# A change to a kernel

A Trainium2 kernel in raw Bass. Each change is traced through the code before it is run; then its result is given, and at the end why.

## The inputs

From the reference program:

~~~python
D_MODEL = 1024
BATCH = 1
SEQ = 256
DEPTH = 2
HEAD_DIM = 64
N_MIX_HEADS = D_MODEL // HEAD_DIM
CONV_WIDTH = D_MODEL // 4
CONV_GROUPS = CONV_WIDTH // HEAD_DIM
RET_HEADS = (N_MIX_HEADS - CONV_GROUPS) // 2
MOBA_HEADS = N_MIX_HEADS - CONV_GROUPS - RET_HEADS
RET_WIDTH = RET_HEADS * HEAD_DIM
MOBA_WIDTH = MOBA_HEADS * HEAD_DIM
IN_COLS = 4 * RET_WIDTH + 3 * MOBA_WIDTH + 3 * CONV_WIDTH
CONV_K = 3
RET_CHUNK = 128
MOBA_BLOCK = 256
MOBA_TOPK = 3
MOBA_Q_CHUNK = 16
REL_BUCKETS = 32
REL_MAX_DIST = 128
ROPE_BASE = 10000.0
D_FF = 256 * ((8 * D_MODEL // 3 + 255) // 256)
DN_ALPHA = (2.0 * DEPTH) ** 0.25
DN_BETA = (8.0 * DEPTH) ** -0.25
LN_EPS = 1e-5
F32 = jnp.float32
CTX_LEN = 256
GRID_W = 64
N_Q_HEADS = 8
N_KV_HEADS = 2
GQA_GROUP = N_Q_HEADS // N_KV_HEADS
Q_WIDTH = N_Q_HEADS * HEAD_DIM
KV_WIDTH = N_KV_HEADS * HEAD_DIM
CONV_WIDTH_2 = D_MODEL - Q_WIDTH
CONV_KERNEL = 31
IN_COLS_2 = Q_WIDTH + 2 * KV_WIDTH + 2 * CONV_WIDTH_2
Q_BLOCK = 128
def setup_inputs(seed=0):
    out = dict(first_inputs(seed))
    for name, value in second_inputs(seed + 1).items():
        if name != "x":
            out[name + "_2"] = value
    return out
def setup_inputs(seed=0):
    import zlib
    import numpy as np
    out = dict(_drawn_inputs(seed))
    spreads = {}
    factors = {'rel_bias': 3.522,
     'q_gain_2': 8.0,
     'k_gain_2': 8.0,
     'conv_b_2': 3.861,
     'ln_g_2': 4.602,
     'ln_b_2': 5.14,
     'beta_attn_2': 5.265,
     'beta_conv_2': 5.383,
     'final_g_2': 2.825}
    for name, (base, spread) in spreads.items():
        noise = np.random.default_rng([zlib.crc32(name.encode()), seed]).standard_normal(out[name].shape)
        drawn = base * np.exp(spread * noise) if base else spread * noise
        out[name] = __import__('jax').numpy.asarray(drawn.astype(out[name].dtype))
    for name, factor in factors.items():
        out[name] = (out[name] * factor).astype(out[name].dtype)
    return out
~~~

## The kernel

This version passes the check below. Parts that the changes do not touch are left out, as marked.

~~~python
from collections import namedtuple
from contextlib import ExitStack
import concourse.bass as bass
import numpy as np
from concourse import mybir
F32 = mybir.dt.float32
I32 = mybir.dt.int32
U32 = mybir.dt.uint32
ALU = mybir.AluOpType
ACT = mybir.ActivationFunctionType
AX = mybir.AxisListType.X
P = 128
D = 1024
S = 256
# ... lines 15 to 17 left out
HD = 64
# ... lines 19 to 28 left out
QW, KVW = QH * HD, KVH * HD
CW2, TAPS2 = 512, 31
# ... lines 31 to 34 left out
EH, EK, TOPK = 8, 128, 16
# ... lines 36 to 62 left out
MODS_N, MODP, MODW = 6, 4, D // 4
MOD_SETUP, MOD_BESIDE = 2, 6
# ... lines 65 to 68 left out
C_ID, C_FLIP, C_IOTA = 0, P, 2 * P
# ... lines 70 to 72 left out
PER_LAYER = ("inputs_loaded rows_loaded late_rows_loaded stored groups_done dve_step silu_ready gates_loaded stat_ready "
             "root_ready norm_ready xT_ready cols_ready proj_ready conv_in_ready rot_ready qkT_ready max_ready probs_ready "
# ... lines 75 to 81 left out
        self.n, self.at = 0, {}
    def mark(self, *name):
        self.n += 1
        self.at[name] = self.n
        return 1
    def of(self, *name):
        return self.at[name]
class Banks:
    def __init__(self, pe, banks):
        self.pe, self.banks, self.i, self.read_out = pe, banks, 0, {}
    def take(self, sem, value):
        b = self.banks[self.i % len(self.banks)]
        self.i += 1
        self.hold(b, sem, value)
        return b
# ... lines 97 to 100 left out
        self.banks, self.i = [x for x in self.in_turn() if x != b], 0
    def put_back(self, b):
        self.banks, self.i = [b] + self.in_turn(), 0
# ... lines 104 to 121 left out
def program(nc, A, out):
    with ExitStack() as ctx:
# ... lines 124 to 135 left out
        small_loaded = sem("small_loaded")
# ... lines 137 to 140 left out
        mod_read = sem("mod_read")
# ... lines 142 to 156 left out
        layers = [layer_signals(l) for l in range(L)]
# ... lines 158 to 162 left out
        rel_dram = nc.dram_tensor("rel_dram", (MOBA_H, 2 * S - 1), F32, kind="Internal")
# ... lines 164 to 166 left out
        C = sbuf("C", [P, C_END])
        ident = C[:, C_ID:C_ID + P]
# ... lines 169 to 185 left out
        G = sbuf("G", [P, MOBA_H * 3 * P])
        RAW = sbuf("RAW", [3 * FT + 6, P])
        SC = DOT[:].rearrange("p t n -> p (t n)").rearrange("p (k m) -> p k m", k=DK)
        XF = X[:].rearrange("p t d -> p (t d)")
        MODB = XF[0:1, 0:D]
        MODS = XF[:, D:D + 2 * MODW].rearrange("p (i n) -> p i n", i=2)
# ... lines 192 to 198 left out
        PS = ctx.enter_context(nc.psum_tensor("PS", [P, 8, 512], F32))
# ... lines 200 to 215 left out
        def transposes(pe, s, banks, groups, name, src, n_k, sem_, base, width=P):
            for j in range(0, n_k, 2):
                b = banks.take(sem_, base + j // 2 + 1)
                for k in range(j, min(j + 2, n_k)):
                    for t in range(TT):
                        o = ((k - j) * TT + t) * P
                        ins = nc.tensor.transpose(PS[:, b, o:o + P], src(t, k), ident)
                ins.then_inc(s.groups_done, groups.mark(name, j // 2))
                groups.at[name, j // 2, "bank"] = b
        def matmul_rows(pe, b, cols, lhs, rhs, n_k, start=True, stop=True):
            for k in range(n_k):
                ins = nc.tensor.matmul(PS[:, b, cols[0]:cols[1]], lhs(k), rhs(k),
# ... lines 228 to 243 left out
        def mod_rows(engine, l, who):
            engine.dma_start(MODR, mod_dram[l][who:who + 1, 0:2 * D].rearrange("o (k p) -> (o k) p", p=P)).then_inc(small_loaded, 16)
        def small_load(sp, l, who):
            mod_rows(sp, l, who)
            small_rows(sp, l)
        def small_rows(sp, l):
            sp.dma_start(COLR[0:TAPS2, :], A["conv_w_2"][l]).then_inc(small_loaded, 16)
            for i, name in enumerate(("conv_b_2", "beta_attn_2", "beta_conv_2")):
                sp.dma_start(COLR[TAPS2 + i:TAPS2 + i + 1, :], A[name].rearrange("(o l) n -> l o n", o=1)[l]).then_inc(small_loaded, 16)
            for i, name in enumerate(("q_gain_2", "k_gain_2")):
                sp.dma_start(GAIN[:, i, :], A[name].rearrange("(o l) n -> l o n", o=1)[l].to_broadcast([P, HD])).then_inc(gains_loaded, 16)
            for i, name in enumerate(("ln_g_2", "ln_b_2")):
                sp.dma_start(LNR[:, i, :], A[name].rearrange("(o l) n -> l o n", o=1)[l].to_broadcast([P, CW2])).then_inc(gains_loaded, 16)
# ... lines 257 to 259 left out
        def pair_slot(n):
# ... lines 261 to 263 left out
            i, half = {SLOT_W0B: (0, 1), SLOT_W1B: (1, 1), SLOT_W0A: (0, 0), SLOT_W1A: (1, 0),
                       SLOT_W2A: (2, 0), SLOT_W2B: (2, 1), SLOT_W3A: (3, 0), SLOT_W3B: (3, 1)}[slot]
            return W[:, i, half * 2 * D:(half + 1) * 2 * D]
# ... lines 267 to 290 left out
        def mod_half(g):
            s0 = {LOWER: 0, UPPER: 2}[MOD_HOME[g]]
            return W[:, s0:s0 + 2, :].rearrange("p s n -> p (s n)").rearrange("p (j k n) -> p j k n", j=MODP, k=DK)
# ... lines 294 to 299 left out
        def mod_bias_row(g):
            return BC["ROW"][2][0:1, :] if g == MOD_SETUP - 1 else MODB
        def mod_src(g):
            l, i = divmod(g, MODS_N)
            n = P * D * D // P
            return A["w_mod_2"][l, i * n:(i + 1) * n].rearrange("(p j k n) -> p j k n", p=P, j=MODP, k=DK)
        def mod_load_piece(sp, g, j):
            sp.dma_start(mod_piece(g, j), mod_src(g)[:, j]).then_inc(mod_landed(g), 16)
        def mod_load(sp, g):
            if MOD_HOME[g] in PIECES:
                for j in range(MODP):
# ... lines 311 to 316 left out
        def mod_pe(pe, s, banks, groups, g):
            pe.wait_ge(mod_landed(g), 16 * sum(MODP if MOD_HOME[i] in PIECES else 1 for i in range(g + 1) if mod_landed(i) is mod_landed(g)))
            pe.wait_ge(mod_bias_loaded, 16 * max(g + 1, MOD_SETUP))
            b = banks.take(mod_read, g + 1)
            for k in range(DK + 1):
                for j in range(MODP):
# ... lines 323 to 331 left out
        def mod_act(act, s, groups, g):
# ... lines 333 to 335 left out
            nc.scalar.copy(MODS[:, g % 2, :], PS[:, groups.at["mod", g, "bank"], 0:MODW]).then_inc(mod_read, 1)
            act.wait_ge(mod_read, g + 1)
            l, i = divmod(g, MODS_N)
            for who in range(2):
                act.dma_start(mod_dram[l, who, i * D:(i + 1) * D].rearrange("(j n) -> j n", j=MODP), MODS[who:P:32, g % 2, :]
                              ).then_inc(mod_stored[g % 2], 16)
        def mod_stored_to(engine, g):
            engine.wait_ge(mod_stored[0], 32 * (g // 2 + 1))
            if g:
                engine.wait_ge(mod_stored[1], 32 * ((g + 1) // 2))
        GAIN = G[:, 0:2 * HD].rearrange("p (i d) -> p i d", i=2)
        MODR = G[0:16, 2 * HD:2 * HD + P]
        COLR = G[0:TAPS2 + 3, 2 * HD + P:2 * HD + P + CW2]
        LNR = G[:, 2 * HD + P + CW2:2 * HD + P + 3 * CW2].rearrange("p (i n) -> p i n", i=2)
        def stream_buffers(ph, latent):
# ... lines 351 to 367 left out
            B["COLC"] = sbuf("COLC", [P, CW2 // P, TAPS2 + 3], at=ph)
            B["MODC"] = sbuf("MODC", [P, 16], at=ph)
# ... lines 370 to 384 left out
                B["EARLY"] = [AR[:, 2 * D:4 * D], G[:, 0:2 * D], B["PROJ2"][:, 0:2 * D], KV[:, 0:2 * D]]
            B["TI"] = sbuf("TI", [P, 2 * EH, TOPK], U32, at=ph)
            B["TF"] = sbuf("TF", [P, 2 * EH, TOPK], at=ph)
            B["BV"] = sbuf("BV", [P, EH, TOPK], at=ph)
            B["BJ"] = sbuf("BJ", [P, EH, TOPK], U32, at=ph)
            B["J"] = sbuf("J", [P, 2, PICKS], U32, at=ph)
            B["JF"] = sbuf("JF", [P, 2, PICKS], at=ph)
            B["EI"] = sbuf("EI", [P, 2 + TT, PICKS], at=ph)
            return B
        HEADS = [[(0, 2), (2, 4), (4, 8)], [(0, 4), (4, 8)]]
        HEADS2 = [[(0, 1), (1, 2), (2, 4), (4, 6), (6, 8)], [(0, 2), (2, 4), (4, 6), (6, 8)]]
        def heads_up_to(heads, t, h):
            return sum(len(heads[i]) for i in range(t)) + sum(h0 < h for h0, _ in heads[t])
        CAT_ORDER = [("O", 0), ("Y", 0), ("Y", 1), ("O", 1)]
# ... lines 399 to 405 stand in the diff
            nc.tensor.transpose(PS[:, b, 136:152], MODR, ident[0:16, 0:16]).then_inc(s.groups_done, groups.mark("cols"))
            groups.at["cols", "bank"] = b
        def stream_pe_turn(pe, s, banks, groups, B, t):
            pe.wait_ge(s.norm_ready, t + 1)
            for j in range(2):
                b = banks.take(s.xT_ready, t * 2 + j + 1)
                for k in range(4):
                    o = (4 * j + k) * P
                    ins = nc.tensor.transpose(PS[:, b, k * P:(k + 1) * P], CT_tok(B)[:, t, o:o + P], ident)
                ins.then_inc(s.groups_done, groups.mark("xT", t, j))
                groups.at["xT", t, j, "bank"] = b
        PROJ2_ORDER = [(c, t) for t in range(TT) for c in range(2)]
        TURNS2 = {0: 0, 1: 1}
        def stream_pe_in(pe, s, banks, groups, B, beside=None, first=0, turned=0):
            for i, (c, t) in enumerate(PROJ2_ORDER):
# ... lines 421 to 427 left out
                b = banks.take(s.proj_ready, i + 1)
# ... lines 429 to 431 left out
            for j in range(8):
# ... lines 433 to 435 left out
                b = banks.take(s.conv_in_ready, j + 1)
# ... lines 437 to 444 left out
        def context_mixer_pe(pe, s, banks, groups, B, beside):
# ... lines 446 to 449 left out
            for i in range(n + 3):
                if i < n:
                    t, h = divmod(i, QH)
                    q0 = HD * (h % 2)
                    b = banks.take(s.probs_ready, i + 1)
# ... lines 455 to 467 left out
                if i == CONV_STEP:
                    pe.wait_ge(s.conv_ready, 2)
                    banks.put_back(5)
                    for t in range(TT):
                        b = banks.take(s.conv_read, t + 1)
                        for j in range(CW2 // P):
                            ins = nc.tensor.transpose(PS[:, b, j * P:(j + 1) * P], B["U"][:, j, t * P:(t + 1) * P], ident)
                        ins.then_inc(s.groups_done, groups.mark("convT", t))
                        groups.at["convT", t, "bank"] = b
                if 2 <= i < n + 2:
                    j = i - 2
                    pe.wait_ge(s.probs_ready, j + 1)
                    b = banks.take(s.probsT_ready, j + 1)
                    for kb in range(nb):
                        ins = nc.tensor.transpose(PS[:, b, kb * P:(kb + 1) * P], B["PR"][:, j % 2, kb * P:(kb + 1) * P], ident)
# ... lines 483 to 497 left out
            for t in range(TT):
                for c in range(2):
                    if t == 0:
                        weights_in(pe, s, 4 + c, 1)
                    b = banks.take(s.y_read, t * 2 + c + 1)
# ... lines 503 to 506 left out
            for g in range(2):
                b = banks.take(s.keysT_ready, g + 1)
                for h in range(4):
                    o = (g * 4 + h) * P
                    ins = nc.tensor.transpose(PS[:, b, h * P:(h + 1) * P], B["KEYS"][:, o:o + P], ident)
# ... lines 512 to 516 left out
            for t in range(TT):
                for c in range(2):
                    b = banks.take(s.mix_read, t * 2 + c + 1)
# ... lines 520 to 528 left out
        def peer_pe(pe, s, banks, groups, B, heads, first=0):
            def turn_h(t):
                pe.wait_ge(s.h_ready, t + 1)
                for j in range(2):
                    b = banks.take(s.xT_ready, 4 + t * 2 + j + 1)
                    for k in range(4):
                        o = (4 * j + k) * P
                        ins = nc.tensor.transpose(PS[:, b, k * P:(k + 1) * P], H[:, t, o:o + P], ident)
                    ins.then_inc(s.groups_done, groups.mark("hT", t, j))
                    groups.at["hT", t, j, "bank"] = b
            def queries(t, u, within=None):
# ... lines 540 to 542 left out
                b = banks.take(s.picksT_ready, heads_up_to(heads, t, h1))
# ... lines 544 to 553 left out
            def scores(t, u):
# ... lines 555 to 559 left out
                bs = [banks.take(s.score_read, 2 * (n - 1) + c + 1) for c in range(2)]
# ... lines 561 to 569 left out
        def latent_mixer_pe(pe, s, banks, groups, B, first):
            nb = 2 * S // P
            turn_h, queries, key_scores = peer_pe(pe, s, banks, groups, B, HEADS2, first)
            def score(i):
                t, h = divmod(i, QH)
                q0 = HD * (h % 2)
                b = banks.take(s.probs_ready, i + 1)
# ... lines 577 to 588 left out
            def turn_probs(j):
                pe.wait_ge(s.probs_ready, j + 1)
                b = banks.take(s.probsT_ready, j + 1)
                for kb in range(nb):
                    ins = nc.tensor.transpose(PS[:, b, kb * P:(kb + 1) * P], B["PR"][:, j % 2, kb * P:(kb + 1) * P], ident)
# ... lines 594 to 607 left out
            def turn_conv(t):
                b = banks.take(s.conv_read, t + 1)
                for j in range(CW2 // P):
                    ins = nc.tensor.transpose(PS[:, b, j * P:(j + 1) * P], B["U"][:, j, t * P:(t + 1) * P], ident)
                ins.then_inc(s.groups_done, groups.mark("convT", t))
                groups.at["convT", t, "bank"] = b
            def turn_branch(name, t):
                b = banks.take(s.catT_ready, CAT_ORDER.index((name, t)) + 1)
                for k in range(4):
                    ins = nc.tensor.transpose(PS[:, b, k * P:(k + 1) * P], B[name][:, t, k * P:(k + 1) * P], ident)
                ins.then_inc(s.groups_done, groups.mark("catT", name, t))
                groups.at["catT", name, t, "bank"] = b
            def product(name, t, c, sem, value):
# ... lines 621 to 624 left out
                b = banks.take(sem, value)
# ... lines 626 to 661 left out
            for g in range(2):
                b = banks.take(s.keysT_ready, g + 1)
                for h in range(4):
                    o = (g * 4 + h) * P
                    ins = nc.tensor.transpose(PS[:, b, h * P:(h + 1) * P], B["KEYS"][:, o:o + P], ident)
# ... lines 667 to 704 left out
        def stream_sp(sp, s, groups, B, l, who, beside=None, first=0, left=False, before=None):
# ... lines 706 to 719 left out
            else:
                before()
                gates()
                if left:
                    sp.wait_ge(left_used, LEFT)
                    sp.dma_start(cs_dram[L - 1], H[:, 0, :]).then_inc(s.stored, 16)
# ... lines 726 to 737 left out
        def stream_act_turn(act, s, groups, B, t):
            act.wait_ge(s.cols_ready, 1)
            for j in range(2):
                act.wait_ge(s.groups_done, groups.of("xT", t, j))
                for k in range(4 * j, 4 * j + 4):
                    ins = nc.scalar.activation(XT[:, k, t * P:(t + 1) * P], PS[:, groups.at["xT", t, j, "bank"], k % 4 * P:(k % 4 + 1) * P],
                                               ACT.Identity, bias=B["MODC"][:, k:k + 1], scale=B["MODC"][:, 8 + k:9 + k])
# ... lines 745 to 753 left out
        def stream_act_in(act, s, groups, B, nk, beside=None, left=False, turned=0, rooted=0):
# ... lines 755 to 779 left out
        def context_mixer_act(act, s, groups, B, beside):
            bank = bank_for(act, s, groups)
            n, nk = TT * QH, S
            def columns_in(name, k0, beta):
                for j in range(2):
                    b = bank(name, j)
                    for k in range(2 * j, 2 * j + 2):
                        ins = nc.scalar.activation(CT[:, k0 + k, :], PS[:, b, (k % 2) * S:(k % 2 + 1) * S], ACT.Copy,
                                                   scale=B["COLC"][:, k, beta:beta + 1])
                    ins.then_inc(s.catT_ready, 1)
            for i in range(n + 2):
                if i - 1 in MOD_STEPS:
                    beside(1 + MOD_STEPS.index(i - 1))
                if i == CONV_STEP - 1:
                    act.wait_ge(s.groups_done, groups.of("conv"))
                    nc.scalar.activation(B["U"][:, 3, :], PS[:, 5, 0:S], ACT.Identity, bias=B["COLC"][:, 3, TAPS2:TAPS2 + 1]).then_inc(s.conv_ready, 1)
# ... lines 796 to 835 left out
        def peer_act(act, s, groups, B, heads):
# ... lines 837 to 847 left out
            def scores_in(t, u):
                h0, h1 = heads[t][u]
                for c in range(2):
                    b = bank("ps", t, u, c)
                    dst = B["SC"][t].rearrange("p (h c k) -> p h c k", c=2, k=EK)[:, h0:h1, c, :]
                    nc.scalar.copy(dst, PS[:, b, 0:(h1 - h0) * P].rearrange("p (h k) -> p h k", h=h1 - h0)).then_inc(s.score_read, 1)
# ... lines 854 to 858 left out
        def latent_mixer_act(act, s, groups, B, left):
# ... lines 860 to 889 left out
            nc.scalar.activation(B["U"][:, 3, :], PS[:, 5, 0:S], ACT.Identity, bias=B["COLC"][:, 3, TAPS2:TAPS2 + 1]).then_inc(s.conv_ready, 1)
# ... lines 891 to 905 left out
            if left:
                act.wait_ge(s.stored, 16)
# ... lines 908 to 960 left out
        def stream_pool(pool, s, groups, B, left=False):
# ... lines 962 to 969 left out
            pool.wait_ge(s.cols_ready, 1)
            for k in range(TAPS2):
                if k in (0, 16):
                    pool.wait_ge(s.groups_done, groups.of(*{0: ("xT", TT - 1, 1), 16: ("u", 7)}[k]))
                nc.gpsimd.tensor_scalar(diag(k), ident, B["COLC"][:, 3, k:k + 1], None, ALU.mult).then_inc(s.diag_ready, 1)
# ... lines 975 to 1001 left out
        def stream_dve_cols(dve, s, groups, B):
            dve.wait_ge(s.groups_done, groups.of("cols"))
            b = groups.at["cols", "bank"]
            nc.vector.tensor_copy(B["MODC"][:, 0:8], PS[:, b, 136:144])
            nc.vector.tensor_scalar(B["MODC"][:, 8:16], PS[:, b, 144:152], 1.0, None, ALU.add)
            nc.vector.tensor_copy(B["COLC"][:].rearrange("p j n -> p (j n)"), PS[:, b, 0:136]).then_inc(s.cols_ready, 1)
        def stream_dve_head(dve, s, norms, groups, B, SRC, t):
            stream_dve_stat(dve, norms, SRC, t)
            if t == 0:
                stream_dve_cols(dve, s, groups, B)
            stream_dve_norm(dve, s, norms, B, SRC, t)
        def stream_dve_in(dve, s, link, norms, groups, B, SRC, l, latent, stage, left=False, turned=0):
# ... lines 1014 to 1027 left out
            dve.wait_ge(gains_loaded, 16 * 4 * (stage + 1))
# ... lines 1029 to 1042 left out
            if latent:
                cos, sin = angles(C_COS2), angles(C_SIN2)
                for a, b in ((0, 8), (8, 10)):
                    src = B["PROJ"][:, :, a * HD:b * HD].rearrange("p t (h d) -> p t h d", h=b - a)
                    q1, q2 = src[:, :, :, 0:32], src[:, :, :, 32:64]
# ... lines 1048 to 1051 left out
                    for half, (f1, f2, op) in enumerate(((cb, sb_, ALU.subtract), (sb_, cb, ALU.add))):
                        nc.vector.tensor_tensor(t1, q1, f1, ALU.mult)
                        link(nc.vector.tensor_tensor(t2, q2, f2, ALU.mult))
                        if a == 0:
                            dst = [B["QR"][:, :, 0:QW].rearrange("p t (h d) -> p t h d", h=n)[:, :, :, half * 32:half * 32 + 32]]
                        else:
                            dst = [kdst[:, :, :, c, half * 32:half * 32 + 32] for c in range(2)]
                        for d in dst:
# ... lines 1060 to 1067 left out
            link(nc.vector.tensor_copy(B["V"][:, v0:v0 + TT, :], B["PROJ"][:, :, QW + KVW:QKV2]))
# ... lines 1069 to 1071 left out
                link(nc.vector.tensor_copy(B["V"][:, 0:TT, :], B["VC"][:].rearrange("p l t n -> p l (t n)")[:, bass.ds(l, 1), :].rearrange("p o n -> p (o n)").rearrange("p (t n) -> p t n", t=TT)))
# ... lines 1073 to 1077 left out
        def taps_for(s, link, B):
            def tap_step(k):
                for j in range(3):
                    tap = B["COLC"][:, j, k:k + 1]
                    if k == 0:
                        ins = nc.vector.tensor_scalar(B["U"][:, j, :], B["PAD"][:, j, 0:S], tap, B["COLC"][:, j, TAPS2:TAPS2 + 1], ALU.mult, ALU.add)
# ... lines 1084 to 1090 left out
        def context_mixer_dve(dve, s, link, norms, groups, B, SRC):
# ... lines 1092 to 1094 left out
            def conv_norm(step):
# ... lines 1096 to 1106 left out
                else:
                    dve.wait_ge(s.conv_read, TT)
                    link(nc.vector.tensor_tensor(B["Y"], B["Y"], LNR[:, 0:1, :].to_broadcast([P, TT, CW2]), ALU.mult))
                    nc.vector.tensor_tensor(B["Y"], B["Y"], LNR[:, 1:2, :].to_broadcast([P, TT, CW2]), ALU.add).then_inc(s.act_in_ready, 1)
# ... lines 1111 to 1119 left out
            statistic(sum_squares(lambda t: B["Y"][:, t, :], CW2))
# ... lines 1121 to 1136 left out
            for t in range(TT):
                dve.wait_ge(s.y_read, 2 * t + 2)
                for c in range(2):
                    dve.wait_ge(s.groups_done, groups.of("mix", c, t))
                    cols = slice(c * 512, (c + 1) * 512)
                    nc.vector.scalar_tensor_tensor(H[:, t, cols], PS[:, groups.at["mix", c, t, "bank"], :], o_scale[:, t:t + 1],
                                                   H[:, t, cols], ALU.mult, ALU.add).then_inc(s.mix_read, 1)
# ... lines 1144 to 1150 left out
        def latent_mixer_dve(dve, s, link, norms, groups, B, SRC):
# ... lines 1152 to 1167 left out
            def squares(src, i, at):
                width = src.shape[-1]
                return nc.vector.tensor_tensor_reduce(PROD[:, 0:width], src, src, 1.0, 0.0, ALU.mult, ALU.add, st[:, i % 2, at:at + 1])
# ... lines 1171 to 1178 left out
            def add_product(name, t, c, scale):
                dve.wait_ge(s.groups_done, groups.of("product", name, t, c))
                dve.wait_ge(s.y_read, 2 * t + c + 1)
                cols = slice(c * 512, (c + 1) * 512)
                nc.vector.scalar_tensor_tensor(H[:, t, cols], PS[:, groups.at["product", name, t, c, "bank"], :], scale,
                                               H[:, t, cols], ALU.mult, ALU.add).then_inc(s.mix_read, 1)
# ... lines 1185 to 1244 left out
        def search_for(dve, s, link, B, heads, latent, silus):
            def best(vals, idx, src, these):
                for rnd in range(2):
                    o = slice(8 * rnd, 8 * rnd + 8)
                    for g in these:
                        ins = nc.vector.max(vals[:, g, o], src[:, g, :])
                    link(ins)
                    for g in these:
                        ins = nc.vector.max_index(idx[:, g, o], vals[:, g, o], src[:, g, :])
                    link(ins)
                    if rnd == 0:
                        for g in these:
                            ins = nc.vector.match_replace(src[:, g, :], vals[:, g, o], src[:, g, :], LOW)
# ... lines 1258 to 1262 left out
            def search_pairs(t, h0, h1):
# ... lines 1264 to 1277 left out
                else:
                    cand = B["CAND"][:, 0:n * PAIRED].rearrange("p (h n) -> p h n", n=PAIRED)
                    o = 0
                    for a0, a1, nb in PAIRED_ROWS:
                        na = a1 - a0
                        dst = cand[:, :, o:o + na * nb].rearrange("p h (a b) -> p h a b", b=nb)
                        ins = nc.vector.tensor_tensor(dst, first[:, :, a0:a1, :].to_broadcast([P, n, na, nb]),
# ... lines 1285 to 1307 left out
                link(nc.vector.scalar_tensor_tensor(B["EI"][:, 0, picks], B["EI"][:, 0, picks], float(EK), B["EI"][:, 1, picks], ALU.mult, ALU.add))
# ... lines 1309 to 1326 left out
        with ExitStack() as ph:
            BC = stream_buffers(ph, False)
            CX = sbuf("CX", [P, TT, D], at=ph)
            of_context = Groups()
# ... lines 1331 to 1333 left out
            PIECES = {FRONT: [AR[:, 0:2 * D], AR[:, 2 * D:4 * D], AR[:, 4 * D:6 * D], BC["QKT"][:]],
                      SECOND: [AR[:, 6 * D:8 * D], HF, KV[:], ACCF], TAIL: [CTF, BC["QKT"][:], ACCF, XTF]}
            VF, EIF = (BC[name][:].rearrange("p t n -> p (t n)") for name in ("V", "EI"))
            SCR = BC["BV"][:].rearrange("p h k -> p (h k)")[0:16, :]
            SCS = BC["TF"][:].rearrange("p g k -> p (g k)")[0:16, 0:P]
            REL = BC["TV"][:].rearrange("p g k -> p (g k)")[0:REL_BUCKETS + 1, 0:MOBA_H]
# ... lines 1340 to 1345 left out
            def setup_pe(pe, banks):
# ... lines 1347 to 1349 left out
                b = banks.take(s.cols_ready, 1)
                nc.tensor.transpose(PS[:, b, 0:16], SCS, ident[0:16, 0:16]).then_inc(s.groups_done, groups.mark("sc"))
# ... lines 1352 to 1354 left out
                b = banks.take(s.proj_ready, 1)
                nc.tensor.matmul(PS[0:MOBA_H, b, 0:2 * S - 1], REL, BUCK, start=True, stop=True).then_inc(s.groups_done, groups.mark("rel"))
                groups.at["rel", "bank"] = b
                pe.wait_ge(s.cols_ready, 1)
                for g in range(MOD_SETUP):
                    mod_pe(pe, s, banks, groups, g)
            def bias_pe(pe, banks):
                s, groups = layers[0], of_setup
                pe.wait_ge(s.late_rows_loaded, 12 * 16)
                for h in range(MOBA_H):
                    b = banks.take(s.score_read, h + 1)
                    nc.tensor.matmul(PS[:, b, 0:NB], flip, HANK[h], start=True, stop=True).then_inc(s.groups_done, groups.mark("bias", h))
                    groups.at["bias", h, "bank"] = b
            def bias_sp(sp):
                for h in range(MOBA_H):
                    for first, n, o in ((P, P, 0), (0, 2 * P, P)):
                        src = bass.AP(rel_dram, h * (2 * S - 1) + first, [[1, P], [1, n]])
                        sp.dma_start(HANK[h][:, o:o + n], src).then_inc(layers[0].late_rows_loaded, 16)
            def bias_act(act):
# ... lines 1374 to 1378 left out
                act.dma_start(bias_dram[:, 0:5 * NB], AR[:, 6 * D:6 * D + 5 * NB]).then_inc(s.stored, 16)
                act.dma_start(bias_dram[:, 5 * NB:6 * NB], HANK[5]).then_inc(s.stored, 16)
            def setup_sp(sp):
# ... lines 1382 to 1385 left out
                for g in range(MOD_SETUP):
                    mod_bias(sp, g)
                sp.dma_start(CX[:], ctx_dram).then_inc(ctx_loaded, 16)
                for g in range(MOD_SETUP):
# ... lines 1390 to 1393 left out
                sp.wait_ge(s.groups_done, of_setup.of("mod", MOD_SETUP - 1))
                mod_bias(sp, MOD_SETUP)
                mod_load(sp, MOD_SETUP)
            def setup_act(act):
                s, groups = layers[0], of_setup
                act.dma_start(REL[0:REL_BUCKETS, :], A["rel_bias"]).then_inc(s.rows_loaded, 16)
                act.dma_start(BUCK, A["buckets"]).then_inc(s.rows_loaded, 16)
                act.wait_ge(s.inputs_loaded, 2 * 16)
                nc.scalar.activation(SCS, SCR, ACT.Silu).then_inc(s.silu_ready, 1)
                act.wait_ge(s.groups_done, groups.of("rel"))
                nc.scalar.copy(RELT, PS[0:MOBA_H, groups.at["rel", "bank"], 0:2 * S - 1]).then_inc(s.proj_ready, 1)
                act.wait_ge(s.proj_ready, 1)
                act.dma_start(rel_dram.ap(), RELT).then_inc(s.stored, 16)
                for t in range(TT):
# ... lines 1408 to 1415 stand in the diff
                link(nc.vector.memset(ONE[:], 1.0))
                link(nc.vector.memset(SC, 0.0))
                link(nc.vector.memset(REL[REL_BUCKETS:REL_BUCKETS + 1, :], 1.0))
                link(nc.vector.memset(eps[:, 0:1], LN_EPS))
                link(nc.vector.memset(eps[:, 1:2], RMS_EPS))
# ... lines 1421 to 1433 stand in the diff
                context_mixer_pe(pe, s, banks, groups, BC, beside)
                for g in range(MOD_BESIDE, L * MODS_N):
                    mod_pe(pe, s, banks, groups, g)
                    if g == BIAS_BEHIND:
                        bias_pe(pe, banks)
            def context_sp(sp):
                s, groups = layers[1], of_context
                setup_sp(sp)
                def beside(late_chunk, gates):
                    sp.wait_ge(s.groups_done, groups.of("proj", 1, 1))
                    mod_load(sp, 4)
                    sp.wait_ge(s.groups_done, groups.of("u", 7))
                    mod_load(sp, 3)
# ... lines 1447 to 1459 left out
                    mod_stored_to(sp, 4)
                    gates()
                stream_sp(sp, s, groups, BC, 0, 1, beside, first=1)
# ... lines 1463 to 1467 left out
                sp.dma_start(cx_dram, CX[:].rearrange("p t d -> p (t d)")).then_inc(s.stored, 16)
# ... lines 1469 to 1474 left out
                sp.wait_ge(layers[0].stored, 16)
# ... lines 1476 to 1484 left out
                sp.wait_ge(layers[0].stored, 3 * 16)
                sp.wait_ge(s.groups_done, groups.of("mod", L * MODS_N - 1))
                mod_stored_to(sp, L * MODS_N - 1)
# ... lines 1488 to 1491 left out
                sp.wait_ge(s.stored, 16)
            def context_act(act):
                s, groups = layers[1], of_context
                def beside(i):
                    mod_act(act, s, groups, MOD_SETUP + i)
                setup_act(act)
                stream_act_in(act, s, groups, BC, S, beside, rooted=TT)
                act.wait_ge(consts_loaded, 16)
                context_mixer_act(act, s, groups, BC, beside)
                for g in range(MOD_BESIDE, L * MODS_N):
                    mod_act(act, s, groups, g)
                    if g == BIAS_BEHIND:
                        bias_act(act)
                for t in range(TT):
                    softmax_act(act, s, BC, t, 0, EH, 1 + t + 1)
            def context_dve(dve):
                s, groups = layers[1], of_context
                setup_dve(dve)
                dve.wait_ge(consts_loaded, 16)
                dve.wait_ge(ctx_loaded, 16)
                link = dve_chain(dve, s)
                norms = norm_steps(dve, s, link)
                for t in range(TT):
                    stream_dve_stat(dve, norms, CX, t)
# ... lines 1516 to 1522 stand in the diff
                for t in range(TT):
                    for h0, h1 in HEADS[t]:
                        search_keys(t, h0, h1)
                    search_pairs(t, 0, EH)
                for t in range(TT):
                    softmax_tail(t, 0, EH, t)
            def context_pool(pool):
                s, groups = layers[1], of_context
                pool.wait_ge(consts_loaded, 16)
                stream_pool(pool, s, groups, BC)
        with ExitStack() as ph:
            PROJ = sbuf("PROJ1", [P, TT, QKV1], at=ph)
            DEC = sbuf("DEC", [P, RET_H, 3 * P], at=ph)
# ... lines 1536 to 1565 left out
            def up_half(i, half):
                s, o = (2 + half, 2) if i % UPS == 0 else (UPS - 1 - i % UPS, 2 * half)
# ... lines 1568 to 1579 left out
            def first_pe(pe):
                for l in range(L):
# ... lines 1582 to 1591 left out
                    b = banks.take(s.cols_ready, 1)
                    nc.tensor.transpose(PS[:, b, 0:3 * FT + 6], RAW[:], ident[0:3 * FT + 6, 0:3 * FT + 6]).then_inc(
                        s.groups_done, groups.mark("cols"))
                    for i, (c, t) in enumerate(PROJ_ORDER):
                        n = PROJ_CH[c][1]
                        if i in TURNS:
# ... lines 1598 to 1600 left out
                            for j in range(2):
                                b = banks.take(s.xT_ready, u * 2 + j + 1)
                                for k in range(4):
                                    o = (4 * j + k) * P
                                    ins = nc.tensor.transpose(PS[:, b, k * P:(k + 1) * P], X[:, u, o:o + P], ident)
# ... lines 1606 to 1611 left out
                        b = banks.take(s.proj_ready, i + 1)
# ... lines 1613 to 1616 left out
                    for j in range(6):
# ... lines 1618 to 1621 left out
                        b = banks.take(s.conv_in_ready, j + 1)
# ... lines 1623 to 1630 left out
                    for h in range(RET_H + 1):
                        if h < RET_H:
                            q0, pair = HD * (h % 2), h // 2
                            b = banks.take(s.ret_ready, h + 1)
# ... lines 1635 to 1638 left out
                        if h >= 1:
# ... lines 1640 to 1642 left out
                            cols = slice(g * HD, (g + 1) * HD)
                            v = [PROJ[:, t, RV + g * HD:RV + (g + 1) * HD] for t in range(TT)]
                            nc.tensor.matmul(PS[:, 4, cols], w[:, 0:P], v[0], start=True, stop=True)
                            nc.tensor.matmul(PS[:, 5, cols], w[:, P:S], v[0], start=True, stop=False)
                            nc.tensor.matmul(PS[:, 5, cols], w[:, S:3 * P], v[1], start=False, stop=True
                                             ).then_inc(s.groups_done, groups.mark("rpv", g))
                    for i in range(MOBA_H + 2):
                        if i < MOBA_H:
                            q0, pair = HD * (i % 2), i // 2
                            b = banks.take(s.act_in_ready, i + 1)
# ... lines 1653 to 1656 left out
                        if 1 <= i <= MOBA_H:
                            j = i - 1
                            pe.wait_ge(s.probs_ready, j + 1)
                            b = banks.take(s.probsT_ready, j + 1)
                            for kb in range(3):
                                ins = nc.tensor.transpose(PS[:, b, kb * P:(kb + 1) * P], PR[:, j % 2, kb * P:(kb + 1) * P], ident)
                            ins.then_inc(s.groups_done, groups.mark("pT", j))
                            groups.at["pT", j, "bank"] = b
                        if i >= 2:
# ... lines 1666 to 1668 left out
                            cols = slice(j * HD, (j + 1) * HD)
# ... lines 1670 to 1672 left out
                            nc.tensor.matmul(PS[:, 4, cols], w[:, 0:P], v[0], start=True, stop=True)
                            nc.tensor.matmul(PS[:, 5, cols], w[:, P:S], v[0], start=True, stop=False)
                            nc.tensor.matmul(PS[:, 5, cols], w[:, S:3 * P], v[1], start=False, stop=True
# ... lines 1676 to 1682 left out
                    for t in range(TT):
                        for c in range(2):
                            if t == 0:
                                weights_in(pe, s, 8 + c, l + 2)
                            b = banks.take(s.mix_read, t * 2 + c + 1)
# ... lines 1688 to 1691 left out
                    for t in range(TT):
                        pe.wait_ge(s.h_ready, t + 1)
                        for j in range(2):
                            b = banks.take(s.xT_ready, 4 + t * 2 + j + 1)
                            for k in range(4):
                                o = (4 * j + k) * P
                                ins = nc.tensor.transpose(PS[:, b, k * P:(k + 1) * P], X[:, t, o:o + P], ident)
# ... lines 1699 to 1706 left out
                    def up(i, r):
# ... lines 1708 to 1711 left out
                        for half in range(2):
                            for j in range(2):
                                for k in range(DK):
                                    ins = nc.tensor.matmul(PS[:, 2 * r + half, j * S:(j + 1) * S], up_half(i, half)[:, k, j * P:(j + 1) * P],
                                                           XT[:, k, :], start=(k == 0), stop=(k == DK - 1))
                            ins.then_inc(s.groups_done, groups.mark("up", i, half))
# ... lines 1718 to 1734 left out
            def first_sp(sp):
                for l in range(L):
# ... lines 1737 to 1741 left out
                    else:
                        sp.wait_ge(cleared, 2)
                        sp.wait_ge(layers[0].stored, 16)
# ... lines 1745 to 1758 left out
                    def load_up(i):
                        for half in range(2):
                            sp.dma_start(up_half(i, half), up_v[i, half]).then_inc(up_loaded[i % UPS], 16)
# ... lines 1762 to 1795 left out
                    if l == 0:
                        sp.wait_ge(beside_used, 2 * PICKS)
                        sp.dma_start(cs_dram[l], PROD[:]).then_inc(s.stored, 16)
# ... lines 1799 to 1876 left out
            def first_dve(dve):
                def columns(l):
                    dve.wait_ge(layers[l].groups_done, of_first[l].of("cols"))
                    nc.vector.tensor_copy(COLS[:], PS[:, 0, 0:3 * FT + 6]).then_inc(layers[l].cols_ready, 1)
                for l in range(L):
                    s, groups = layers[l], of_first[l]
                    link = dve_chain(dve, s)
                    if l == 0:
                        dve.wait_ge(cleared, 1)
                        nc.vector.tensor_scalar(ALPHAI[:], ident, ALPHA, None, ALU.mult)
# ... lines 1887 to 1911 left out
                    for half, (f1, f2, op) in enumerate(((cos, sin, ALU.subtract), (sin, cos, ALU.add))):
                        nc.vector.tensor_tensor(T1, qk[:, :, :, 0:32], f1, ALU.mult)
                        link(nc.vector.tensor_tensor(T2, qk[:, :, :, 32:64], f2, ALU.mult))
                        ins = nc.vector.tensor_tensor(qr[:, :, :, half * 32:half * 32 + 32], T1, T2, op)
                        if half == 0:
# ... lines 1917 to 2000 left out
                    for t in range(TT):
                        for c in range(2):
                            dve.wait_ge(s.groups_done, groups.of("mix", c, t))
                            cols = slice(c * 512, (c + 1) * 512)
# ... lines 2005 to 2054 left out
            def first_pool(pool):
                for l in range(L):
                    fetches = 2 * PICKS - (LEFT if l else 0)
                    for n in range(fetches):
                        if l == 0 and n in (0, 2):
                            pool.wait_ge(layers[1].picks_ready, 1 + n // 2)
                        if l == 0 and n == 6:
                            pool.wait_ge(layers[0].stored, 3 * 16)
                        if l == 0 and n == RING:
                            pool.wait_ge(layers[1].groups_done, of_context.of("mod", 10))
# ... lines 2065 to 2067 left out
                        if n == PICKS + 40:
                            pool.wait_ge(layers[l].groups_done, of_first[l].of("mix", 1, TT - 1))
                            if l:
                                pool.wait_ge(layers[0].stored, 16)
# ... lines 2072 to 2085 left out
        def keys_pe_cols(pe, s, banks, groups, B):
            pe.wait_ge(keys_loaded, 16 * 6)
            b = banks.take(s.cols_ready, 2)
            nc.tensor.transpose(PS[:, b, 0:16], MODR, ident[0:16, 0:16]).then_inc(s.groups_done, groups.mark("kcols"))
# ... lines 2090 to 2103 left out
        def keys_sp(sp, s, B):
            sp.wait_ge(s.picks_ready, TT * EH)
            sp.wait_ge(s.stored, 16)
            for dst, src in ((KX, cx_dram.rearrange("p (t d) -> p t d", t=TT)), (KS, cs_dram.rearrange("t p d -> p t d")),
# ... lines 2108 to 2111 left out
                sp.dma_start(dst, src).then_inc(keys_loaded, 16)
        def keys_act_rows(act, s, groups, B):
            act.wait_ge(s.cols_ready, 2)
# ... lines 2115 to 2127 left out
        def keys_dve(dve, s, link, groups, B, statistic, inverse, step):
# ... lines 2129 to 2138 left out
            elif step == 1:
# ... lines 2140 to 2144 left out
                nc.vector.tensor_copy(B["MODC"][:, 0:8], PS[:, b, 0:8])
                nc.vector.tensor_scalar(B["MODC"][:, 8:16], PS[:, b, 8:16], 1.0, None, ALU.add).then_inc(s.cols_ready, 1)
# ... lines 2147 to 2168 left out
        with ExitStack() as ph:
# ... lines 2170 to 2250 left out
            def latent_act(act):
                for l in range(L):
# ... lines 2253 to 2259 left out
                    for n in range(TT * PICKS):
# ... lines 2261 to 2291 left out
                        nc.scalar.activation(SCALE[:, n % NSCALE, :], ident, ACT.Copy, scale=COEF[:, t, one]).then_inc(s.scale_ready, 1)
# ... lines 2293 to 2480 left out
~~~

## The check

Each version is built for the chip and then run in the instruction-level simulator with its race detector on. The run must end, and the outputs must be finite and agree with the reference within bounds. A version can fail by a data race, a semaphore race, a deadlock, NaN or inf, wrong values, a read of memory that it has not written, or a refusal by the build. The simulator fills memory that was never written with NaN and refuses most reads of bytes that still belong to an earlier tile. The race detector takes semaphore waits and drains, with what follows from them, as order. Queue order serves between TensorE's matmuls and transposes, except in the row-tile case below; on another engine it does not order a compute instruction's write after an earlier compute instruction's read, whatever the distance. It also counts as data races, when nothing orders them, two engines on one PSUM bank and 32-partition quadrant, reads included; two matmuls from different row tiles of one tiling mode into one bank and quadrant; and two Pool instructions in which different Q7 cores both read or both write the same 16 partitions, the cores being counted from each operand's start partition. A wait on an engine's compute instruction covers its earlier compute instructions. Most reads of SBUF or PSUM bytes last written under another tensor's name are refused, padding included.

## Change 1, to the kernel above

~~~diff
--- before.py
+++ after.py
@@ -399,7 +399,7 @@
         CONV_STEP = 12
         MOD_STEPS = (3, 7, 11)
         def stream_pe_cols(pe, s, banks, groups, stage):
-            pe.wait_ge(small_loaded, 16 * 5 * (stage + 1))
+            pe.wait_ge(small_loaded, 16 * (5 * (stage + 1) - 1))
             b = banks.take(s.cols_ready, 1)
             for j in range(CW2 // P):
                 nc.tensor.transpose(PS[:, b, j * 34:j * 34 + 34], COLR[:, j * P:(j + 1) * P], ident[0:34, 0:34])
@@ -1408,8 +1408,6 @@
                     root(act, layers[1], 1, t, 1.0 / D, 1)
                 for g in range(MOD_SETUP):
                     mod_act(act, s, groups, g)
-                mod_stored_to(act, MOD_SETUP - 1)
-                mod_rows(act, 0, 1)
             def setup_dve(dve):
                 s, groups = layers[0], of_setup
                 link = dve_chain(dve, s)
@@ -1421,13 +1419,37 @@
                 link(nc.vector.memset(BASE[:], 0.0))
                 dve.wait_ge(s.groups_done, groups.of("sc"))
                 nc.vector.tensor_copy(SC[:, :, 0:2], PS[:, groups.at["sc", "bank"], 0:16].rearrange("p (w k) -> p k w", w=2)).then_inc(s.cols_ready, 1)
+            def context_pe_cols(pe, banks):
+                s, groups = layers[1], of_context
+                pe.wait_ge(small_loaded, 16 * 4)
+                b = banks.take(s.cols_ready, 1)
+                for j in range(CW2 // P):
+                    ins = nc.tensor.transpose(PS[:, b, j * 34:j * 34 + 34], COLR[:, j * P:(j + 1) * P], ident[0:34, 0:34])
+                ins.then_inc(s.groups_done, groups.mark("cols"))
+                groups.at["cols", "bank"] = b
+                b = banks.take(s.cols_ready, 1)
+                for g in range(MOD_SETUP):
+                    pe.wait_ge(mod_read, g + 1)
+                    for half in range(2):
+                        o = (2 * g + half) * P
+                        ins = nc.tensor.transpose(PS[:, b, o:o + P], MODS[:, g, half * P:(half + 1) * P], ident)
+                ins.then_inc(s.groups_done, groups.mark("modT"))
+                groups.at["modT", "bank"] = b
+            def context_dve_cols(dve):
+                s, groups = layers[1], of_context
+                dve.wait_ge(s.groups_done, groups.of("modT"))
+                for g in range(MOD_SETUP):
+                    src = PS[:, groups.at["modT", "bank"], 2 * g * P:2 * (g + 1) * P].rearrange("p (h j w) -> p h j w", h=2, j=MODP)[:, :, :, 1]
+                    dst = BC["MODC"][:, 8 * g:8 * g + 8].rearrange("p (j h) -> p h j", h=2)
+                    nc.vector.tensor_scalar(dst, src, float(g), None, ALU.add)
+                nc.vector.tensor_copy(BC["COLC"][:].rearrange("p j n -> p (j n)"), PS[:, groups.at["cols", "bank"], 0:136]).then_inc(s.cols_ready, 1)
             def context_pe(pe):
                 s, groups = layers[1], of_context
                 banks = Banks(pe, [0, 1, 2, 3, 4, 5])
                 setup_pe(pe, banks)
                 for t in range(TT):
                     stream_pe_turn(pe, s, banks, groups, BC, t)
-                stream_pe_cols(pe, s, banks, groups, 0)
+                context_pe_cols(pe, banks)
                 def beside(banks, i):
                     mod_pe(pe, s, banks, groups, MOD_SETUP + i)
                 stream_pe_in(pe, s, banks, groups, BC, beside, first=1, turned=TT)
@@ -1516,7 +1538,8 @@
                     dve.wait_ge(s.stat_ready, t + 1)
                 for t in range(TT):
                     stream_dve_norm(dve, s, norms, BC, CX, t)
-                stream_dve_cols(dve, s, groups, BC)
+                context_dve_cols(dve)
+                dve.wait_ge(layers[0].stored, 16)
                 stream_dve_in(dve, s, link, norms, groups, BC, CX, 0, False, 0, turned=TT)
                 context_mixer_dve(dve, s, link, norms, groups, BC, CX)
                 search_keys, search_pairs, softmax_tail = search_for(dve, s, link, BC, HEADS, False, 1)
~~~

### Trace

1. The hunks, in order.
- `stream_pe_cols`: the wait on `small_loaded` goes from 16·5·(stage+1) to 16·(5·(stage+1)−1).
- `setup_act`: `mod_stored_to(act, MOD_SETUP - 1)` and `mod_rows(act, 0, 1)` go. This removes waits on `mod_stored[0]`, `mod_stored[1]` and one DMA into MODR.
- New `context_pe_cols`: four COLR transposes into one bank, four MODS transposes into another, groups "cols" and "modT".
- New `context_dve_cols`: fills MODC from "modT" and COLC from "cols", one `cols_ready` increment.
- `context_pe` and `context_dve` call these. DVE gains `wait_ge(layers[0].stored, 16)`.

2. Counts on `small_loaded`. `small_rows` issues conv_w_2 and three rows, so four increments of 16. The old stage 0 needed 80: four from SP and one from `mod_rows(act, 0, 1)`. With that DMA gone stage 0 supplies 64, and `pe.wait_ge(small_loaded, 16 * 4)` asks for exactly that. At stage 1 the total is 64 + 80 = 144 = 16·9, the new formula. At stage 2 it is 224 = 16·14. Each wait is the full total issued so far, so no partial DMA can satisfy it.

3. Is the value layout right? `mod_act` stores `MODS[who:P:32, g % 2, :]` as "(j n)", so partition 32j+who holds mod[g·1024 + 256j + n]. The context stream used who = 1. The transpose places MODS[q, g, 128·half + p] at PS[p, b, (2g+half)·128 + q]. The view "(h j w)" with j = 4 over 256 columns gives w = 32, and index 1 picks q = 32j+1. The value is mod[1024g + 128(2j+half) + p].
The old path had MODC[p, k] = mod[128k + p]. The destination "(j h) -> h j" writes column 8g + 2j + h, so k = 8g + 2j + half: equal. First column: g=0, j=0, h=0 gives k=0; a middle one, g=0, j=2, h=1, gives k=5; the last, g=1, j=3, h=1, gives k=15. The addend `float(g)` is 0 for the shift and 1 for the scale, as in the old `1.0` on 8:16.

4. Operands. Four 128-column fp32 transposes fill 512 columns, exactly one 2 KiB bank; the largest `o` is 384. The DVE source is one PSUM tensor with steps 128 and 32 elements, destination SBUF steps 1 and 2, both [128, 2, 4]. The Trainium skill allows VectorE reads of PSUM at any element-aligned address; strides cost only speed.

5. Could the other rows of MODS be unwritten or hold NaN? `nc.scalar.copy(MODS[:, g % 2, :], PS[:, ..., 0:MODW])` writes all 128 partitions and already read all of that PSUM. SC is `memset(SC, 0.0)` before columns 0:2 are filled, so the spare stationary columns are zero. The matmul body is partly left out, but the full-partition copy was in the passing kernel under the same memory checks, and its source rows come from zero weights plus the ONE/bias row.

6. Order into MODS. ACT copies and increments `mod_read`; PE waits for g+1, thus 1 then 2, before each pair. The next write of MODS slot 0 is `mod_act(2)`, which depends on group ("mod", 2) because it reads that bank. PE issues `mod_pe(2)` from `beside`, after `context_pe_cols`, on the same `groups`, so that completion covers the modT transposes. The write-after-read closes.

7. The stores of g = 0 and 1 also read MODS, and the removed `mod_stored_to` made ACT wait for 32 on each. What now holds `mod_act(2)` and `mod_act(3)`? Three lines at the head of `mod_act` are left out. In the tail loop over g from MOD_BESIDE, ACT reuses the two slots with only `mod_act` (and one bias step) between, so a reuse wait by slot must lie there for the old version to be free of races. Whether it starts at g = 2 is not printed; this is the main residual risk.

8. Banks. Takes run: sc 0, rel 1, mod0 2, mod1 3, xT 4, 5, 0, 1, then cols 2 and modT 3. Bank 2 was held for `mod_read` 1 and bank 3 for `mod_read` 2, both met by ACT. Projection now starts at bank 4 instead of 3, held for `xT_ready` 1, which ACT gives after `cols_ready`. Projection needs that XT data anyway.
Both new banks are released by `cols_ready` 1, incremented on the last DVE copy; the two `tensor_scalar` reads precede it and are covered. DVE waits on "modT", marked after "cols", so both banks are complete.
The later rotation shifts by one around the set-aside bank 5; the set-aside code is left out, while takes carry their own hold.

9. Cycle? "modT" needs `mod_read` 2, which needs ACT's setup and PE's setup, both earlier. `norm_ready` precedes the turns and needs ACT's roots, issued before `mod_act`. ACT reaches its `cols_ready` wait only after `setup_act`. No instruction waits on its own successor.

10. What else did the old chain order? The ACT DMA `rel_dram.ap(), RELT` was issued earlier, and RELT likely shares a context buffer (VF and EIF are made there; the line is left out). The new `dve.wait_ge(layers[0].stored, 16)` before `stream_dve_in` covers DVE's writes of V and EI. The only increment reachable then is the rel store; the bias stores come from ACT after the mixer, which needs DVE past this wait. So no second increment can satisfy it.
The mod_dram readers remain behind `mod_stored_to(sp, 4)` and `mod_stored_to(sp, L * MODS_N - 1)`. MODR is not read in this stream now; `keys_pe_cols` reads it after `keys_loaded`.

11. MODC and COLC are written by DVE before `cols_ready`, and `stream_act_turn` and Pool wait for `cols_ready`. The `cols_ready` count from this phase stays 1.

12. Weighing: layout, counts, banks and order agree. The riskiest new access is the PE read of MODS, closed by `pe.wait_ge(mod_read, g + 1)` before it and by ACT's dependence on the later "mod" group after it. What remains is a possible race on unseen lines over MODS stores or a buffer shared with RELT. The forecast is a pass.

Verdict before the run: it passes the check (chance of passing: 77 in 100).

### Result

The version passed the check. It also gave the right result on a Trainium2 chip.

## Why change 1 passed

A near version failed with a data race:

~~~text
RaceCondition: Single-core race (core 0)
WRITE(V) without proper synchronization with prior op READ(V) that updates stored_0 to 16, but this WRITE only waited on stored_0 >= 0. The prior op is SDMA packets on HWDGE queue of Activation (qActDynamicHW) engines 0,1,2,3,4,5 (#2 on engine 0).
Prior Instruction I-7018 : ACT DMACopy wait:S[proj_ready_0]>=1 out=[dt.float32@rel_dram_set:[[511, 6], [1, 511]]] in=[dt.float32@V_set:[[512, 6], [1, 511]]] queue=qActDynamicHW mode=Copy oob_is_err=True cce_op=AluOpType.bypass single_packet=False ant_dge_precooked=True  update:S[stored_0]+=16
[cut]
~~~

From that version to this one:

~~~diff
--- before.py
+++ after.py
@@ -1540,4 +1540,5 @@
                     stream_dve_norm(dve, s, norms, BC, CX, t)
                 context_dve_cols(dve)
+                dve.wait_ge(layers[0].stored, 16)
                 stream_dve_in(dve, s, link, norms, groups, BC, CX, 0, False, 0, turned=TT)
                 context_mixer_dve(dve, s, link, norms, groups, BC, CX)
~~~

The place most easily broken is the setup store `act.dma_start(rel_dram.ap(), RELT)`. The near version's message shows that it reads `V_set` on the Activation queue, engines 0 to 5, and raises `stored_0` to 16. DVE later writes V in `link(nc.vector.tensor_copy(B["V"][:, v0:v0 + TT, :], ...))`.

In the kernel before the change the likely cover was indirect. `mod_rows(act, 0, 1)` ran later on the same queue, and PE's wait for 80 on `small_loaded` included its completion; DVE followed through "cols". Its 16 rows give k = 16, engines 0 to 5 included, and a skill page says that a later descriptor's completion on one queue of an engine guarantees that the earlier one has finished reading. The change deletes that DMA. The new chain, `mod_read` to "modT" to DVE, depends on ACT's copies and on loads issued by SP, but not on the completion of this store or of a later DMA on the Activation queue.

The near version therefore wrote V having "only waited on stored_0 >= 0". The one added line, `dve.wait_ge(layers[0].stored, 16)`, orders the write after the full completion. The bias stores on that semaphore come from ACT after the context mixer, so they cannot supply the 16 early.

The deciding rule, from the message, is that the V write must wait for the DMA's read. The MODC layout also agrees: k = 8g + 2j + half, with 1 added for the scale.

The trace in hindsight. The forecast was right. Step 10 decided it: it tied the new wait to the `rel_dram` store and to DVE's writes of V. "RELT likely shares a context buffer" was a guess; the near version's message confirms `V_set`. The step did not say what had ordered the pair before, likely the removed `mod_rows` DMA. The recounts hold: 64, 144 and 224 on `small_loaded`; banks 2 and 3 for "cols" and "modT"; 32 on each `mod_stored`. Step 7 rested on the left-out head of `mod_act`, step 5 partly on the left-out matmul body. The pass settles that the checker finds no race on MODS reuse and no NaN there.

To carry over. When a change removes a DMA and the wait that counted it, check which earlier DMAs on that queue were ordered only through its completion, and give their buffer's next writer a wait on their own semaphore.
